# A change to a kernel

A Trainium2 kernel in raw Bass. Each change is traced through the code before it is run; then its result is given, and at the end why.

## The inputs

From the reference program:

~~~python
D_MODEL = 1024
BATCH = 1
SEQ = 256
DEPTH = 1
HEAD_DIM = 64
SCALE = HEAD_DIM ** -0.5
NEG_INF = -1e30
EPS = 1e-6
A_GROUPS = ((128, 1), (512, 4), (2048, 16))
A_HEADS_PER_GROUP = 4
A_HEADS = A_HEADS_PER_GROUP * len(A_GROUPS)
A_WIDTH = A_HEADS * HEAD_DIM
A_OUT = A_HEADS_PER_GROUP * HEAD_DIM
A_BLOCK = max(w // d for w, d in A_GROUPS)
LRU_WIDTH = D_MODEL // 2
LRU_BLOCKS = 8
LRU_BLOCK_DIM = LRU_WIDTH // LRU_BLOCKS
CONV_WIDTH = 4
LRU_C = 8.0
C_HEADS = 8
C_WIDTH = C_HEADS * HEAD_DIM
MOBA_BLOCK = 256
MOBA_TOPK = 3
MOBA_Q_CHUNK = 32
REL_BUCKETS = 32
REL_MAX_DIST = 2048
REL_HEADS = A_HEADS + C_HEADS
FFN_HIDDEN = -(-8 * D_MODEL // (3 * 256)) * 256
IN_SIZES = (A_WIDTH, A_WIDTH, A_WIDTH, LRU_WIDTH, LRU_WIDTH, C_WIDTH, C_WIDTH, C_WIDTH, 3 * D_MODEL)
IN_COLS = sum(IN_SIZES)
DEPTH_2 = 2
ROPE_THETA = 10000.0
Q_BLOCK = 128
A_HEADS_2 = 8
A_KV_HEADS = 2
A_WINDOW = 128
B_HEADS = 4
IDX_HEADS = 4
IDX_DIM = 64
IDX_TOPK_MAX = 256
C_HEADS_2 = 4
C_NOPE = 64
def setup_inputs(seed=0):
    out = dict(first_inputs(seed))
    for name, value in second_inputs(seed + 1).items():
        if name != "x":
            out[name + "_2"] = value
    return out
def setup_inputs(seed=0):
    import zlib
    import numpy as np
    out = dict(_drawn_inputs(seed))
    spreads = {}
    factors = {'lru_ba': 8.0,
     'lru_bx': 6.514,
     'attn_sinks_2': 5.63,
     'c_q_norm_g_2': 4.216,
     'c_kv_norm_g_2': 8.0}
    for name, (base, spread) in spreads.items():
        noise = np.random.default_rng([zlib.crc32(name.encode()), seed]).standard_normal(out[name].shape)
        drawn = base * np.exp(spread * noise) if base else spread * noise
        out[name] = jnp.asarray(drawn.astype(out[name].dtype))
    for name, factor in factors.items():
        out[name] = (out[name] * factor).astype(out[name].dtype)
    return out
~~~

## The kernel

This version passes the check below. Parts that the changes do not touch are left out, as marked.

~~~python
import math
from contextlib import ExitStack
import numpy as np
import concourse.bass as bass
from concourse import mybir
F32 = mybir.dt.float32
F32R = mybir.dt.float32r
ALU = mybir.AluOpType
ACT = mybir.ActivationFunctionType
AX = mybir.AxisListType
P = 128
S = 256
TT = S // P
D = 1024
KD = D // P
# ... lines 16 to 29 left out
IN2 = 1892
N_EXP, D_EXP = 16, 256
IDX_HEADS = 4
IDX_W_SCALE = (4 * 64) ** -0.5
IDX_TOPK = 64
C2_SCALE = 96 ** -0.5
ALPHA = (2 * LAYERS) ** 0.25
EPS_LN = 1e-5
C_QR, C_KVR = 256, 128
AQ, AK, AV, BQ, BK, BV, IQ, IK, IW, CQ, CKV, CKR = 0, 512, 640, 768, 1024, 1088, 1152, 1408, 1472, 1476, 1732, 1860
TW = 2048
def both_halves(tile):
    return [(tile, 0), (tile, 1)]
COL_TILES = [0, 3, 1, 4] + both_halves(6) + [2, 5, 8] + list(range(9, 16)) + both_halves(17) + [16]
GATE_PAIRS = 6
COL_TILES += [x for p in range(GATE_PAIRS) for x in both_halves(19 + 2 * p)]
N_COL = len(COL_TILES)
HALVES_DONE = [n for n, x in enumerate(COL_TILES) if isinstance(x, tuple) and x[1]]
G_NOW = GATE_PAIRS - 1
T_PA, T_PB, T_PC, T_WO = 31, 32, 34, 36
# ... lines 50 to 57 stand in the diff
N_RUN = len(MOE_SEQ)
GROUP_BANK = (0, 1, 0)
Y_PLACE = (1, 3, 2)
PUT_AT = 5
DOWN_BANKS = (4, 6)
GU_BANKS = (0, 1)
PAIR_BANK = 3
PAIR_IN_AFTER = {("A", 1): (0, 0), ("B", 1): (0, 1), ("A", 2): (0, 2), ("D", 0): (0, 3),
                 ("B", 2): (1, 0), ("D", 1): (1, 1), ("B", 4): (1, 2), ("D", 2): (1, 3)}
PAIR_OUT_AFTER = {("D", 8): (0, 0), ("B", 10): (0, 1), ("D", 9): (1, 0), ("B", 11): (1, 1)}
PAIR_TURN_AT = (2, 4)
PAIR_LAST = 11
def wide(e):
    return e < 4
def first_product(p):
    return sum(2 if wide(e) else 1 for e in MOE_SEQ[:p])
def run_begins(p):
    return p == 0 or (wide(MOE_SEQ[p]), MOE_SEQ[p] // 4) != (wide(MOE_SEQ[p - 1]), MOE_SEQ[p - 1] // 4)
def run_ends(p):
    return p == N_RUN - 1 or run_begins(p + 1)
# ... lines 78 to 80 left out
def moe_order():
    order, turned, paired, pair_in = [], {}, {}, {}
    def split_tiles():
        return sum(kind in "ABD" for kind, e, part in order)
    def add(kind, e):
        order.extend((kind, e, part) for part in range(parts_of(kind, e)))
        if (kind, e) in PAIR_IN_AFTER:
            order.append(("P",) + PAIR_IN_AFTER[kind, e])
            if order[-1][2] == 3:
                pair_in[split_tiles() - 1] = order[-1][1]
        if (kind, e) in PAIR_OUT_AFTER:
            order.append(("Q",) + PAIR_OUT_AFTER[kind, e])
    for p in range(N_RUN):
        add("A", MOE_SEQ[p])
        if p >= 2:
            add("D", MOE_SEQ[p - 2])
        if p >= 1:
            turned[split_tiles() - 1] = p - 1
        add("B", MOE_SEQ[p])
        if p in PAIR_TURN_AT:
            paired[split_tiles() - 1] = PAIR_TURN_AT.index(p)
    add("D", MOE_SEQ[N_RUN - 2])
    turned[split_tiles() - 1] = N_RUN - 1
    add("D", MOE_SEQ[N_RUN - 1])
    return order, turned, paired, pair_in
RAW_ORDER, TURN_AFTER, PAIR_TURN_AFTER, PAIR_IN_DONE = moe_order()
# ... lines 107 to 113 stand in the diff
def moe_used(l, kind, e):
    return moe_tile(l, kind, e, parts_of(kind, e) - 1) + 1
def pair_tile(l, kind, x, i):
    return l * len(PAIR_ORDER) + PAIR_ORDER.index((kind, x, i))
def raw_sequence():
    at, pair_at = {}, {}
    seq = []
    def add(slot, transfers, table, n):
        table[n] = len(seq)
        seq.append((slot, transfers, table is pair_at, n))
    for n in range(T_L):
        add(n % 3, 1, at, n)
    for l in range(LAYERS):
        for j in range(J_MOE):
            n = T_L + l * L_TILES + j
            add(n % 3, 1, at, n)
        for i, (kind, e, part) in enumerate(RAW_ORDER):
            if kind in "PQ":
                add(i % RAW, 4 if kind == "P" else 2, pair_at, pair_tile(l, kind, e, part))
            else:
                add(i % RAW, 1 if kind == "D" else 2, at, moe_tile(l, kind, e, part))
# ... lines 135 to 207 left out
class Chain:
    def __init__(self, eng, sem, base=0, per=0, turn=0):
        self.eng, self.sem, self.base, self.per, self.turn, self.n = eng, sem, base, per, turn, 0
    def __call__(self, ins, apart=None):
        self.n += 1
        ins.then_inc(self.sem, 1)
        if apart:
            apart(self.eng, self.sem, self.turn * self.per + (self.base + self.n))
        else:
            self.wait()
    def wait(self):
        self.eng.wait_ge(self.sem, self.turn * self.per + (self.base + self.n))
def build(nc, I, out):
    with ExitStack() as ctx:
# ... lines 222 to 228 left out
        raw = sb("raw", [P, 3, TW])
        whi = sb("whi", [P, 3, TW], F32R)
        wlo = sb("wlo", [P, 3, TW], F32R)
# ... lines 232 to 237 left out
        x_tok = sb("x_tok", [P, TT, D])
# ... lines 239 to 261 left out
        gates = carve(R1, TT, 3 * D)
# ... lines 263 to 267 left out
        merged = carve(R2, TT, D)
# ... lines 269 to 277 left out
        xn1 = carve(R3 + 16, TT, D)
# ... lines 279 to 300 left out
        g_fin = carve(o1, D)
        ln_g = carve(o1 + 3328, D)
        ln_b = carve(o1 + 4352, D)
        mix_tok = carve(o1 + 5376, TT, D)
# ... lines 305 to 326 left out
        more_sums = carve(m1 + 440 + TW + 38, 8, 2)
# ... lines 328 to 331 left out
        key_sb = carve(m1 + 440 + TW, 8)
        sorted_key = carve(m1 + 440 + TW + 8, 8)
        above = carve(m1 + 440 + TW + 16, 4, 4)
        rank = carve(m1 + 440 + TW + 32, 4)
        gsl_pair = carve(m1 + 440 + TW + 36, 2)
# ... lines 337 to 341 left out
        raw_more = [carve(m1 + 440, TW), carve(2 * KD * SLOTS, TW), carve(2 * KD * SLOTS + TW, TW)]
# ... lines 343 to 401 left out
        hi_made, lo_made, tile_used = sem("hi_made"), sem("lo_made"), sem("tile_used")
# ... lines 403 to 487 left out
        def unit_layer(i):
            kind = "A" if i < 6 else "C" if i < 9 else "B"
            c = i if kind == "A" else (i - 6) % 3
            late = 4 if kind == "A" else 2
            two = 1 if c < late else 2
            t, w, j0 = (1, S, c) if c < late else (0, P, 2 * (c - late))
            if kind == "A":
# ... lines 495 to 506 left out
            if kind == "B":
# ... lines 508 to 511 left out
            if kind == "A":
# ... lines 513 to 531 left out
        def _(sp):
            def room(i):
# ... lines 534 to 536 left out
                elif n >= 0:
# ... lines 538 to 550 left out
            for t in range(TT):
                sp.dma_start(x_tok[:, t, :], I["x"][0, t * P:(t + 1) * P, :]).then_inc(x_in[t], 16)
            for n, tile in enumerate(COL_TILES):
                if isinstance(tile, tuple):
                    load(n, 0, TW, w_in[:, 4 * tile[1]:4 * tile[1] + 4, tile[0] * 256:tile[0] * 256 + 512])
                else:
                    load(n, 0, TW, w_in[:, :, tile * 256:(tile + 1) * 256])
            load(T_PA, 0, TW, I["p_a"][0].rearrange("(k p) c -> p k c", p=P))
            for j in range(2):
                load(T_PB + j, 0, TW, I["p_b"][0].rearrange("(k p) c -> p k c", p=P)[:, :, j * 512:(j + 1) * 512])
            for j in range(2):
                load(T_PC + j, 0, TW, I["p_c"][0].rearrange("(k p) c -> p k c", p=P)[:, :, j * 512:(j + 1) * 512])
            for j in range(4):
                load(T_WO + j, 0, TW, I["w_out"][0].rearrange("(a k p) c -> a p k c", k=2, p=P)[j])
            w_gu = I["w_gu"][0].rearrange("(k p) c -> p k c", p=P)
            w_dn = I["w_down"][0].rearrange("(a k p) c -> a p k c", k=2, p=P)
            load(T_FFN, 0, TW, w_gu[:, :, 0:256])
            load(T_FFN + 1, 0, TW, w_gu[:, :, FFN:FFN + 256])
            with sp.Fori(1, FFN_E) as e:
                load(T_FFN - 1, e, TW, w_gu[:, :, bass.ds(e * 256, 256)])
                load(T_FFN, e, TW, w_gu[:, :, bass.ds(e * 256 + FFN, 256)])
                load(T_FFN + 1, e, TW, w_dn[e - 1])
            load(T_FFN + 3 * FFN_E - 1, 0, TW, w_dn[FFN_E - 1])
# ... lines 574 to 584 left out
            for l in range(LAYERS):
                t0 = T_L + l * L_TILES
# ... lines 587 to 590 left out
                for i, (j, c0, bank) in enumerate(L_SINGLES):
                    load(t0 + j, 0, TW, w_in2[l, :, :, c0:c0 + 256])
                    if i == 0:
                        load(t0 + J_UKV, 0, 512, I["w_ukv_2"][l])
                for j in range(4):
                    load(t0 + J_WO + j, 0, TW, w_o2[l * 4 + j])
# ... lines 597 to 612 left out
                def gate_up(e, half):
                    kind = "AB"[half]
                    kk = 4 // parts_of(kind, e)
                    for part in range(parts_of(kind, e)):
                        load_gate_up(moe_tile(l, kind, e, part), row(e), 4 * half + kk * part, kk)
                def down(e):
                    c = D // parts_of("D", e)
                    for part in range(parts_of("D", e)):
                        load(moe_tile(l, "D", e, part), 0, 2 * c, w_d[row(e)][:, :, part * c:(part + 1) * c])
# ... lines 622 to 639 left out
                for p, e in enumerate(MOE_SEQ):
                    gate_up(e, 0)
                    pair_tiles("A", e)
                    if p >= 2:
                        down(MOE_SEQ[p - 2])
                        pair_tiles("D", MOE_SEQ[p - 2])
                    gate_up(e, 1)
                    pair_tiles("B", e)
# ... lines 648 to 651 left out
            sp.dma_start(rows[:, 0, :], x_tok[:, 0, :]).then_inc(out_done, 16)
            for half in range(2):
                cols = slice(half * 512, half * 512 + 512)
                sp.wait_ge(tok_ready, 8 * LAYERS - 1 + half)
                sp.dma_start(rows[:, 1, cols], x_tok[:, 1, cols]).then_inc(out_done, 16)
# ... lines 657 to 764 left out
        def _(pe):
            link = Chain(pe, pe_seq)
            def tile_ready(c, v=0):
                pe.wait_ge(lo_made, v * 3 + (c + 1))
# ... lines 769 to 772 left out
            def cols_tile(c, v, bank, n, rows, parts=(0, 1)):
                tile_ready(c, v)
# ... lines 775 to 777 left out
                for part in parts:
# ... lines 779 to 787 left out
                if parts[-1] == 1:
                    last.then_inc(tile_used, 1)
            def down_tile(c, v, hi, lo, first, last=0):
                tile_ready(c, v)
# ... lines 792 to 800 left out
                if not last:
# ... lines 802 to 804 left out
                    x.then_inc(tile_used, 1)
# ... lines 806 to 811 left out
                if last == 1:
                    rows(1, 1, (0,))
                    turn_early(last, 1, 0)
                    rows(1, 1, (1,)).then_inc(tile_used, 1)
                else:
                    rows(1, 1).then_inc(tile_used, 1)
            def turn_early(nth, t, half):
                pe.wait_ge(x_added, 4 * nth - 4 + 2 * t + half + 1)
                for k in range(4 * half, 4 * half + 4):
                    x = pe.transpose(early_at(t, k), x_tok[:, t, k * P:(k + 1) * P], ident)
                x.then_inc(early_full, 1)
            def turn(src, t, before, by_four=False, first_bank=0, halves=(0, 1)):
                for half in halves:
                    pe.wait_ge(tok_ready, before + 2 * t + half + 1)
                    for i in range(4):
                        k = 4 * half + i
                        cols = src[:, t, half * 512:half * 512 + 512].rearrange("p (d j) -> p j d", j=4)[:, i, :] if by_four else \
                            src[:, t, k * P:(k + 1) * P]
                        x = pe.transpose(ps[:, first_bank + 2 * t + half, i * P:(i + 1) * P], cols, ident)
                    x.then_inc(tr_full, 1)
# ... lines 832 to 849 left out
            def keep_warm(bank, n, rows=idle_rows):
                for _ in range(n):
                    pe.matmul(ps[:, bank, :].rearrange("p (a b) -> p a b", a=2), rows[:, 0, 0:P], rows, start=True, stop=True)
# ... lines 853 to 878 left out
            keep_warm(3, 12)
# ... lines 880 to 882 left out
            keep_warm(3, 6)
            for t in range(TT):
                pe.wait_ge(diag_set, t + 1)
                for k in range(KD):
                    o = ps[:, 4 + k // 2, (k % 2) * S + t * P:(k % 2) * S + (t + 1) * P]
                    x = pe.matmul(o, x_tok[:, t, k * P:(k + 1) * P], diag[:, t, :], start=True, stop=True)
                    if t == TT - 1 and k % 2:
                        x.then_inc(k_full, 1)
            def both_tile(c, v, bank, parts=(0, 1)):
                tile_ready(c, v)
                wh = whi[:, c % 3, :].rearrange("p (k c) -> p k c", k=KD)
                wl = wlo[:, c % 3, :].rearrange("p (k c) -> p k c", k=KD)
                for part in parts:
# ... lines 896 to 903 left out
                if parts[-1] == 1:
                    x.then_inc(tile_used, 1)
# ... lines 906 to 923 left out
            def first_gate(c):
# ... lines 925 to 951 left out
                x.then_inc(tile_used, 1)
            def rows_half(s, t):
# ... lines 954 to 962 left out
                if t:
                    x.then_inc(tile_used, 1)
            for s in range(N_COL):
# ... lines 966 to 978 left out
                elif paired:
                    tile_ready(s)
# ... lines 981 to 1043 left out
            tile_ready(T_PA)
            project(T_PA, 2, 2, 0, 1)
            pe.wait_ge(ring_free, N_COL)
            project(T_PA, 0, 2, 0, 0).then_inc(tile_used, 1)
            pe.wait_ge(hb_lo, 1)
            for j in range(2):
                tile_ready(T_PB + j)
                project(T_PB + j, 4 + 2 * j, 4, 2, 0)
                project(T_PB + j, 5 + 2 * j, 4, 2, 1).then_inc(tile_used, 1)
            pe.wait_ge(p_read, 1)
            for j in range(2):
                tile_ready(T_PC + j)
# ... lines 1056 to 1058 left out
                project(T_PC + j, 2 * j + 1, 4, 6, 1).then_inc(tile_used, 1)
# ... lines 1060 to 1092 left out
            for l in range(LAYERS):
                v = l * (L_TILES // 3)
                lk = link
                def half_columns(q, half, t, each=None, rounded=None, remainders=None):
                    w = L_PAIRS[q][1]
                    n = T_L + 3 * v + 2 * q + half
# ... lines 1099 to 1109 left out
                        k = 4 * half + i
                        pe.matmul(o, act_hi[:, k, m], wh[:, i, :], start=k == 0, stop=False)
                        pe.matmul(o, act_hi[:, k, m], wl[:, i, :], start=False, stop=False)
                    remainders()
                    for i in range(4):
                        k = 4 * half + i
                        x = pe.matmul(o, act_lo[:, k, m], wh[:, i, :], start=False, stop=k == KD - 1)
                    return x
                if l == 0:
                    for t in range(TT):
                        for half in range(2):
                            tile_ready(T_L + half)
                            x = half_columns(0, half, t, lambda k: pe.wait_ge(early_lo, 2 * KD + KD * t + k + 1))
                            if t:
                                x.then_inc(tile_used, 1)
                            elif half == 0:
                                turn_early(2, 1, 0)
                                turn_early(2, 1, 1)
                        if t == 0:
# ... lines 1129 to 1146 stand in the diff
                    x.then_inc(tb_full, 1)
                def tb_wait(b):
                    pe.wait_ge(tb_free, l * 9 + b)
                def pairs(c0, n):
                    return [h[:, t, c0 + i * P:c0 + (i + 1) * P] for i in range(n) for t in range(TT)]
                def doubled(which):
                    return [twice[which][:, t, :] for t in range(TT)]
                def pair_columns(q, half, t):
                    if half == 0:
                        pe.wait_ge(ring_free, l * 8 + (N_COL + 2 * q - 1 + t))
                    tile_ready(T_L + 2 * q + half, v)
                    x = half_columns(q, half, t)
                    if half and t == 0:
                        x.then_inc(cols_half, 1)
                    if t == 1:
                        x.then_inc(tile_used, 1)
                def columns(i, parts=(0, 1)):
                    j, c0, bank = L_SINGLES[i]
                    if parts[0] == 0:
                        pe.wait_ge(ring_free, l * 8 + (N_COL + 5 + i))
                    cols_tile(T_L + j, v, bank, 256, True, parts)
                def up_queries():
                    pe.wait_ge(idx_relu, l + 1)
                    pe.wait_ge(cn_lo, l + 1)
                    tile_ready(T_L + J_UQ, v)
                    s = (T_L + J_UQ) % 3
# ... lines 1173 to 1178 left out
                    x.then_inc(tile_used, 1)
                def up_keys():
                    tile_ready(T_L + J_UKV, v)
                    s = (T_L + J_UKV) % 3
# ... lines 1183 to 1185 left out
                    x.then_inc(tile_used, 1)
# ... lines 1187 to 1239 left out
                def out_part(j, t, halves=(0, 1)):
                    n = T_L + J_WO + j
                    tile_ready(n, v)
# ... lines 1243 to 1252 left out
                    if t == 1 and halves[-1] == 1:
                        x.then_inc(tile_used, 1)
                def route(t, half, products):
                    n = T_L + J_RT
# ... lines 1257 to 1265 left out
                for i in range(U_PER + 3):
# ... lines 1267 to 1277 left out
                    if i in WARM:
                        keep_warm(2 if i == 1 else 3, WARM[i])
# ... lines 1280 to 1298 left out
                turn(x_tok, 0, l * 8, True)
                keep_warm(5, 6)
                tile_ready(T_L + J_RT, v)
                pe.wait_ge(tr_lo, l * 12 + 5)
                route(0, 0, (0, 1, 2))
                keep_warm(5, 4)
                turn(x_tok, 1, l * 8, True)
# ... lines 1306 to 1312 left out
                x.then_inc(tile_used, 1)
# ... lines 1314 to 1319 left out
                keep_warm(7, 6)
# ... lines 1321 to 1327 left out
                keep_warm(7, 6)
# ... lines 1329 to 1346 left out
                def half_hidden(kind, p):
                    e = MOE_SEQ[p]
                    parts = parts_of(kind, e)
                    kk = 4 // parts
                    xs_hi, xs_lo = (act_hi, act_lo) if wide(e) else (xg_hi, xg_lo)
                    for part in range(parts):
                        n = moe_tile(l, kind, e, part)
                        tile_ready(n)
                        wh = whi[:, n % 3, 0:TW // parts].rearrange("p (two k c) -> p two k c", two=2, k=kk)
                        wl = wlo[:, n % 3, 0:TW // parts].rearrange("p (two k c) -> p two k c", two=2, k=kk)
                        k0 = (0 if kind == "A" else 4) + part * kk
                        for i, q in enumerate((0, 1) if wide(e) else (e // 4 - 1,)):
                            j = first_product(p) + i
                            if kind == "A" and part == 0 and j < 2:
                                pe.wait_ge(xg_l, l * KD + j + 1)
                            if kind == "A" and part == 0 and j >= 2:
# ... lines 1363 to 1368 left out
                            if kind == "B" and wide(e) and i == 0 and part == parts - 1:
                                x.then_inc(m_gu, 1)
                        x.then_inc(tile_used, 1)
# ... lines 1372 to 1422 left out
                def down(p):
                    e = MOE_SEQ[p]
                    parts = parts_of("D", e)
                    first, last = run_begins(p), run_ends(p)
                    for part in range(parts):
                        n = moe_tile(l, "D", e, part)
                        tile_ready(n)
                        if part == 0:
                            pe.wait_ge(m_lo2, l * N_RUN + p + 1)
                        wh = whi[:, n % 3, 0:TW // parts].rearrange("p (c d) -> p c d", c=2)
                        wl = wlo[:, n % 3, 0:TW // parts].rearrange("p (c d) -> p c d", c=2)
                        for q in range(2 if wide(e) else 1):
# ... lines 1435 to 1437 left out
                            for half in range(part, 2 // parts + part):
# ... lines 1439 to 1442 left out
                            if p in FLUSH and q == 0 and part == parts - 1:
                                x.then_inc(row_done, 1)
                        x.then_inc(tile_used, 1)
# ... lines 1446 to 1452 left out
                def last_down(t, half):
                    n = moe_tile(l, "D", MOE_SEQ[N_RUN - 1])
# ... lines 1455 to 1461 left out
                for p in range(N_RUN):
                    half_hidden("A", p)
                    pair_tiles("A", MOE_SEQ[p])
                    if p >= 2:
# ... lines 1466 to 1468 left out
                        pair_tiles("D", MOE_SEQ[p - 2])
                    if p >= 1:
                        turn_hidden(p - 1)
                    half_hidden("B", p)
                    if p == 0:
                        gather_gates()
                    pair_tiles("B", MOE_SEQ[p])
# ... lines 1476 to 1492 left out
                tile_ready(moe_tile(l, "D", MOE_SEQ[N_RUN - 1]))
# ... lines 1494 to 1499 left out
                last_down(1, 1).then_inc(tile_used, 1)
        @block.scalar
        def _(act):
            link = Chain(act, act_seq)
            def split_hi(c, v=0, n=TW):
                if isinstance(v, int):
                    act.wait_ge(raw_in[raw_slot(c + 3 * v)], landed(c + 3 * v))
                else:
                    act.wait_ge(raw_in[c % 3], v * 16 + 16 * (c // 3 + 1))
                if not (isinstance(v, int) and c + 3 * v < 3):
                    act.wait_ge(tile_used, v * 3 + (c - 2))
                act.activation(whi[:, c % 3, 0:n], raw_of(c, v)[:, 0:n], ACT.Copy).then_inc(hi_made, 1)
            def turned_hi(n, dst, first_bank):
                for t in range(TT):
                    for half in range(2):
                        act.wait_ge(tr_full, n * 4 + (2 * t + half + 1))
                        act.activation(dst[:, 4 * half:4 * half + 4, t * P:(t + 1) * P],
                                       ps[:, first_bank + 2 * t + half, :].rearrange("p (k c) -> p k c", k=4), ACT.Copy).then_inc(tr_hi, 1)
            def exps(u, n):
# ... lines 1519 to 1527 left out
                if u.get("kind") == "A":
# ... lines 1529 to 1540 left out
            for t in range(TT):
                act.wait_ge(x_in[t], 16)
                act.activation(xn1[:, t, :], x_tok[:, t, :], ACT.Square,
                               accum_out=squares[:, t:t + 1]).then_inc(sq_sum, 1)
            split_hi(0)
# ... lines 1546 to 1551 left out
            def sum_squares(nth):
                for t in range(TT):
                    for half in range(2):
                        act.wait_ge(x_added, 4 * nth - 4 + 2 * t + half + 1)
                        act.activation(squared[2 * t + half], x_tok[:, t, half * 512:half * 512 + 512], ACT.Square,
# ... lines 1557 to 1563 left out
            split_hi(1)
            def evac_rows(s, t):
                ct = COL_TILES[s][0]
                if t:
                    act.wait_ge(tile_used, s + 1)
# ... lines 1569 to 1572 left out
                elif ct == 17:
                    dst = vc[:, t, :]
                else:
# ... lines 1576 to 1578 left out
                    dst = gates[:, t, c:c + 512]
                act.activation(dst, ps[:, (s - 1 + t) % 2, :], ACT.Sigmoid if ct == 19 + 2 * G_NOW else ACT.Copy).then_inc(ring_free, 1)
            def evac(s):
# ... lines 1582 to 1586 left out
                act.wait_ge(tile_used, s + 1)
# ... lines 1588 to 1590 left out
                elif ct < 6:
                    dst = ka[:, 2 * (ct - 3):2 * (ct - 3) + 2, :]
                elif ct < 9:
                    dst = va[:, :, (ct - 6) * 256:(ct - 5) * 256]
                elif ct < 11:
# ... lines 1596 to 1599 left out
                elif ct < 13:
                    dst = gb[:, 2 * (ct - 11):2 * (ct - 11) + 2, :]
                elif ct < 15:
                    dst = qc[:, 2 * (ct - 13):2 * (ct - 13) + 2, :]
                elif ct < 17:
# ... lines 1605 to 1609 left out
            for s in range(N_COL):
# ... lines 1611 to 1636 left out
                split_hi(s + 2)
# ... lines 1638 to 1658 left out
                if s in (29, 30):
                    if s == 29:
                        act.wait_ge(ring_free, 29)
                    g = gates[:, s - 29, 0:G_NOW * 512]
# ... lines 1663 to 1666 left out
            for n in range(T_PA + 2, T_WO):
                split_hi(n)
            split_hi(T_WO)
            split_hi(T_WO + 1)
# ... lines 1671 to 1674 left out
            split_hi(T_WO + 2)
            split_hi(T_WO + 3)
            split_hi(T_FFN)
            split_hi(T_FFN + 1)
# ... lines 1679 to 1682 left out
            def experts(c0, v0, count):
# ... lines 1684 to 1688 left out
                def hidden(e, c, v, dst=hid_hi):
                    act.wait_ge(t_ready, e + 1)
                    if c is not None:
                        act.wait_ge(tile_used, v * 3 + (c + 1))
                    act.activation(dst, f_t.rearrange("p (a b) -> p a b", a=2), ACT.Copy).then_inc(hid_h, 1)
                split_hi(c0 + 2, v0)
                split_hi(c0 + 3, v0)
                silu(0, c0, v0)
                hidden(0, None, 0)
                split_hi(c0 + 4, v0)
                split_hi(c0 + 5, v0)
                silu(1, c0 + 2, v0)
                split_hi(c0 + 6, v0)
                def body(e, last):
                    hidden(e - 1, c0 - 2, v0 + e)
                    split_hi(c0 + 1, v0 + e)
                    split_hi(c0 + 2, v0 + e)
                    silu(e, c0 - 1, v0 + e)
                    if not last:
                        split_hi(c0 + 3, v0 + e)
# ... lines 1709 to 1711 left out
                split_hi(T_L)
                hidden(count - 1, None, 0, hid2_hi)
            experts(T_FFN, 0, FFN_E)
            for l in range(LAYERS):
                v = l * (L_TILES // 3)
                if l == 0:
                    split_hi(T_L + 1)
# ... lines 1719 to 1728 left out
                def evac_pair(q, t):
                    if t == 0:
                        act.wait_ge(cols_half, l * 3 + q + 1)
                    else:
                        act.wait_ge(tile_used, l * L_TILES + (T_L + 2 * q + 2))
# ... lines 1734 to 1739 left out
                def evac_single(i):
                    j, c0, bank = L_SINGLES[i]
                    act.wait_ge(tile_used, l * L_TILES + (T_L + j + 1))
# ... lines 1743 to 1754 left out
                def split(j):
                    split_hi(T_L + j, v, L_SIZES.get(j, TW))
                one = lambda x: x.rearrange("p (a b) -> p a b", a=1)
                split(2)
                if l == 0:
                    act.wait_ge(rstd_ready, 6)
                    evac_pair(0, 0)
                    split(3)
                else:
                    split(3)
# ... lines 1765 to 1771 left out
                split(4)
                block_out(0, [(iq_t, 0, 4), (one(ik_t), 4, 2)])
                split(5)
# ... lines 1775 to 1784 left out
                split(6)
# ... lines 1786 to 1791 left out
                split(7)
# ... lines 1793 to 1799 left out
                split(8)
                act.wait_ge(tile_used, l * L_TILES + (T_L + J_UQ + 1))
                for t in range(TT):
                    act.activation(q_c[:, t, :], ps[:, 4 + t, 0:384], ACT.Copy).then_inc(ukv_sb, 1)
                split(9)
                evac_single(0)
                split(10)
                act.wait_ge(tile_used, l * L_TILES + (T_L + J_UKV + 1))
# ... lines 1808 to 1810 left out
                split(11)
# ... lines 1812 to 1820 left out
                for i in range(U_PER + 2):
# ... lines 1822 to 1833 left out
                    if i == 5:
                        split(12)
# ... lines 1836 to 1838 left out
                for j in range(13, 15):
                    split(j)
                for t in range(TT):
# ... lines 1842 to 1845 left out
                    if t == 0:
                        act.activation(by_rows(xt_hi, t), by_fours(x_tok, t), ACT.Copy).then_inc(xt_h, 1)
                act.wait_ge(tile_used, l * L_TILES + (T_L + J_RT + 1))
                act.activation(gt_sb, ps[0:16, 4, 0:S], ACT.Exp, scale=-1.0).then_inc(rt_exp, 1)
                act.activation(by_rows(xt_hi, 1), by_fours(x_tok, 1), ACT.Copy).then_inc(xt_h, 1)
                act.wait_ge(rt_exp, l + 1)
                act.activation(rt[2][0:16, 0, 0:1], gt_sb[:, 0:1], ACT.Silu)
                def split(kind, e):
                    for part in range(parts_of(kind, e)):
                        split_hi(moe_tile(l, kind, e, part), 0, TW // parts_of(kind, e))
                def gathered(k):
                    act.wait_ge(xg_full, l * KD + k + 1)
                    act.activation(xg_pairs[:, k, :], ps[:, k, 2 * P:2 * P + 64], ACT.Copy)
                    act.activation(xg_hi[:, k, 0:2 * P], ps[:, k, 0:2 * P], ACT.Copy).then_inc(xg_h, 1)
                def silu(p):
                    e = MOE_SEQ[p]
                    for q in range(2 if wide(e) else 1):
# ... lines 1863 to 1865 left out
                        else:
                            act.wait_ge(tile_used, moe_used(l, "B", e))
                        act.activation(silu_at[j % 2], ps[:, GU_BANKS[j % 2], 0:256], ACT.Silu).then_inc(m_silu, 1)
                def hidden(p):
                    act.wait_ge(m_turned, l * N_RUN + p + 1)
                    n = 2 if wide(MOE_SEQ[p]) else 1
                    act.activation(hs_hi[:, 0:n, :, :].rearrange("p s c q -> p (s c q)"), ps[:, 2, 0:n * 256], ACT.Copy)\
                        .then_inc(m_hi2, 1)
                def silu_pair(x):
                    act.wait_ge(pair_used, pair_tile(l, "P", x, 3) + 1)
                    act.activation(pair_silu_at, ps[:, PAIR_BANK, 0:256], ACT.Silu).then_inc(pair_silu, 1)
                def hidden_pair(x):
                    act.wait_ge(pair_turned, l * 2 + x + 1)
                    act.activation(hidden_pairs[:, x, :, :].rearrange("p c q -> p (c q)"), ps[:, 2, 0:256], ACT.Copy).then_inc(pair_hidden, 1)
                def out_rows(g):
                    b = DOWN_BANKS[GROUP_BANK[g]]
                    if g == 2:
                        act.wait_ge(pair_used, pair_tile(l, "Q", 1, 1) + 1)
                    else:
                        act.wait_ge(tile_used, moe_used(l, "D", 4 * g + 7))
                    act.activation(xg_hi[:, :, g * P:(g + 1) * P], banks(b, b + 2).rearrange("p (k d) -> p k d", d=P),
                                   ACT.Copy).then_inc(y_hi, 1)
# ... lines 1888 to 1896 stand in the diff
                        silu(0)
                    if kind == "B" and e != MOE_SEQ[0]:
                        silu(MOE_SEQ.index(e))
                    if n < len(MOE_ORDER):
                        split_hi(T_L + l * L_TILES + J_MOE + n, 0, TW // parts_of(*MOE_ORDER[n][0:2]))
                    if kind == "D" and MOE_SEQ.index(e) in GROUP_END:
                        out_rows(e // 4 - 1)
                    if n - 3 in PAIR_IN_DONE:
                        silu_pair(PAIR_IN_DONE[n - 3])
                    if (kind, e) == ("B", PAIR_LAST):
                        out_rows(2)
                    if n - 3 in TURN_AFTER:
                        hidden(TURN_AFTER[n - 3])
                    if n - 3 in PAIR_TURN_AFTER:
                        hidden_pair(PAIR_TURN_AFTER[n - 3])
                    if (kind, e) == ("B", MOE_SEQ[PUT_AT]):
                        act.wait_ge(putt_full, l + 1)
                        act.activation(put_t[:, 0:3, :], banks(6, 8)[:, 0:768].rearrange("p (q t) -> p q t", q=3), ACT.Copy)\
                            .then_inc(putt_sb, 1)
                if l < LAYERS - 1:
                    split_hi(T_L, v + L_TILES // 3)
                    split_hi(T_L + 1, v + L_TILES // 3)
        @block.vector
        def _(dve):
            link = Chain(dve, dve_seq)
            def split_lo(c, v=0, n=TW):
# ... lines 1923 to 1925 left out
            def stats(lk, t, half):
                lk(dve.bn_stats(st[:, t, 6 * half:6 * half + 6], x_tok[:, t, half * 512:half * 512 + 512]))
# ... lines 1928 to 1933 left out
            def turned_lo_half(n, t, half, first_bank=0):
                dve.wait_ge(tr_hi, n * 4 + (2 * t + half + 1))
                a = (slice(None), slice(4 * half, 4 * half + 4), slice(t * P, (t + 1) * P))
                dve.tensor_tensor(act_lo[a], ps[:, first_bank + 2 * t + half, :].rearrange("p (k c) -> p k c", k=4), act_hi[a].bitcast(F32),
# ... lines 1938 to 1940 left out
            def logits(u, n, lk):
# ... lines 1942 to 1954 left out
                if u.get("kind") == "A":
# ... lines 1956 to 1962 left out
            def outs(u, n, lk):
# ... lines 1964 to 1966 left out
                if u.get("kind") == "A":
# ... lines 1968 to 1977 left out
            for t in range(TT):
                dve.wait_ge(sq_sum, t + 1)
                dve.tensor_scalar(var[:, t:t + 1], squares[:, t:t + 1], 1.0 / D, EPS_RMS, ALU.mult, ALU.add).then_inc(var_ready, 1)
# ... lines 1981 to 2076 left out
            dve.wait_ge(tile_used, T_PA + 1)
            dve.wait_ge(g_sig, 2)
            dve.wait_ge(ring_free, N_COL)
            dve.tensor_tensor(merged, banks(0, 4).rearrange("p (t d) -> p t d", t=TT), gates[:, :, 0:D], ALU.mult)\
                .then_inc(p_read, 1)
            dve.wait_ge(p_read, 1)
            for i, (c, b0) in enumerate(((T_PB, 4), (T_PB + 1, 6), (T_PC, 0), (T_PC + 1, 2))):
                split_lo(T_PB + 2 + i)
                dve.wait_ge(tile_used, c + 1)
                half = i % 2
                g = gates[:, :, D + 512 * i:D + 512 * i + 512]
# ... lines 2088 to 2100 left out
            def early_sums(used, nth, rest):
                def add(t, half):
                    dve.wait_ge(*((tile_used, used) if t and half else (early_out, 3 * nth - 2 + 2 * t + half)))
                    x = x_tok[:, t, half_of(half)]
# ... lines 2105 to 2115 left out
                def mean_square(t):
                    dve.wait_ge(sq_sum, 4 * nth - 2 + 2 * t + 2)
                    link(dve.tensor_tensor(var[:, t:t + 1], squares[:, 2 * t:2 * t + 1], squares[:, 2 * t + 1:2 * t + 2], ALU.add))
                    dve.tensor_scalar(var[:, t:t + 1], var[:, t:t + 1], 1.0 / D, EPS_RMS, ALU.mult, ALU.add).then_inc(var_ready, 1)
# ... lines 2120 to 2137 left out
            def experts(c0, v0, count):
# ... lines 2139 to 2141 left out
                def gate(e, c, v):
                    dve.wait_ge(tile_used, v * 3 + (c + 1))
# ... lines 2144 to 2150 left out
                def product(e, c, v):
                    dve.wait_ge(tile_used, v * 3 + (c + 1))
# ... lines 2153 to 2193 left out
                split_lo(T_L)
                hidden(count - 1, hid2_hi, hid2_lo)
            experts(T_FFN, 0, FFN_E)
            early_sums(T_L, 2, lambda: split_lo(T_L + 1))
            def layer(l, last):
                v = l * (L_TILES // 3)
                lk = link
                def split(j):
                    split_lo(T_L + j, v, L_SIZES.get(j, TW))
# ... lines 2203 to 2214 left out
                split(2)
                idx_rope(0)
                split(3)
# ... lines 2218 to 2221 left out
                split(4)
                split(5)
# ... lines 2224 to 2241 left out
                split(6)
# ... lines 2243 to 2250 left out
                split(7)
                strike_out(3)
                split(8)
                split(9)
# ... lines 2255 to 2268 left out
                for i in range(U_PER + 3):
# ... lines 2270 to 2275 left out
                    if i == 5:
                        split(10)
                    if i == U_PER:
                        mix_turned(0)
                    if i == U_PER + 1:
                        split(11)
                split(12)
                mix_turned(1)
                if l == 0:
                    dve.wait_ge(g_in, 16)
                    for t in range(TT):
                        lk(dve.scalar_tensor_tensor(out=x_tok[:, t, :], in0=x_tok[:, t, :], scalar=rstd[:, t:t + 1], in1=g_fin,
                                                    op0=ALU.mult, op1=ALU.mult))
                split(13)
                def layer_norm(t, parts=2, only=None):
                    for part in range(parts) if only is None else only:
                        c = slice(part * D // parts, (part + 1) * D // parts)
                        lk(dve.scalar_tensor_tensor(out=x_tok[:, t, c], in0=x_tok[:, t, c], scalar=mv[:, t, 0:1], in1=ln_g[:, c],
                                                    op0=ALU.subtract, op1=ALU.mult))
                        dve.scalar_tensor_tensor(out=x_tok[:, t, c], in0=x_tok[:, t, c], scalar=rstd[:, t:t + 1], in1=ln_b[:, c],
                                                 op0=ALU.mult, op1=ALU.add).then_inc(tok_ready, 2 // parts)
                def add_scaled(t, half, bank):
                    x = x_tok[:, t, half_of(half)]
                    return dve.scalar_tensor_tensor(out=x, in0=x, scalar=ALPHA, in1=ps[:, bank + half, :], op0=ALU.mult, op1=ALU.add)
                def add_plain(t, half, bank):
                    x = x_tok[:, t, half_of(half)]
                    return dve.tensor_tensor(x, x, ps[:, bank + half, :], ALU.add)
                for t in range(TT):
                    for half in range(2):
                        if t and half:
                            dve.wait_ge(tile_used, l * L_TILES + (T_L + J_WO + 4))
# ... lines 2307 to 2311 left out
                    if t == 0:
                        split(14)
# ... lines 2314 to 2321 left out
                def rest_of(t, halves):
                    dve.wait_ge(xt_h, l * 2 + t + 1)
                    dve.tensor_tensor(by_rows(xt_lo, t)[:, halves, :, :], by_fours(x_tok, t)[:, halves, :, :],
# ... lines 2325 to 2359 left out
                lk(dve.tensor_tensor(place, place, one_g, ALU.mult))
                lk(dve.tensor_reduce(pos, place, AX.X, ALU.add))
                for t in range(TT):
                    ins = dve.tensor_scalar(put[:, t, :], cst[:, C_SLOT:C_SLOT + SLOTS], pos[:, t:t + 1], None, ALU.is_equal)
                ins.then_inc(put_ready, 1)
                for t in range(TT):
                    rest_of(t, slice(1, 2))
                dve.tensor_scalar(inside, pos, 4.0 * S, None, ALU.is_lt)
                beaten(flat(bi), 8, ALU.is_gt)
                lk(over(8, cnt8, ALU.add))
                def gates():
                    g3 = flat(gates_t).rearrange("p (g k) -> p g k", k=4)
                    lk(dve.scalar_tensor_tensor(out=g3, in0=cnt8.rearrange("p (g k) -> p g k", k=4), scalar=1.5,
                                                in1=spread(flat(one_g), 2, 4), op0=ALU.is_lt, op1=ALU.mult))
                    lk(dve.tensor_tensor(gates_t, gates_t, sc, ALU.mult))
                    lk(dve.tensor_reduce(rs[:, 0:2], gates_t, AX.X, ALU.add))
                    lk(dve.reciprocal(rs[:, 0:2], rs[:, 0:2]))
                    lk(dve.tensor_tensor(gates_t, gates_t, spread(rs[:, 0:2], 2, N_EXP), ALU.mult))
                    lk(dve.tensor_reduce(g4, gates_t.rearrange("p t (g k) -> p t k g", k=4), AX.X, ALU.add))
                    dve.tensor_copy(g4_hi, g4).then_inc(g4_h, 1)
# ... lines 2380 to 2386 stand in the diff
                    dve.wait_ge(xg_h, l * KD + k + 1)
                    dve.tensor_tensor(xg_lo[:, k, 0:2 * P], ps[:, k, 0:2 * P], xg_hi[:, k, 0:2 * P].bitcast(F32), ALU.subtract).then_inc(xg_l, 1)
                def product(p):
                    e = MOE_SEQ[p]
                    for i, q in enumerate((0, 1) if wide(e) else (e // 4 + 1,)):
                        j = first_product(p) + i
                        dve.wait_ge(m_silu, l * 16 + j + 1)
                        dve.scalar_tensor_tensor(out=prod_at[j % 2], in0=ps[:, GU_BANKS[j % 2], 256:512],
                                                 scalar=gsl[:, q, e % 4:e % 4 + 1], in1=silu_at[j % 2],
                                                 op0=ALU.mult, op1=ALU.mult).then_inc(m_prod, 1)
                def hidden(p):
                    dve.wait_ge(m_hi2, l * N_RUN + p + 1)
                    n = 2 if wide(MOE_SEQ[p]) else 1
                    w = lambda x: x[:, 0:n, :, :].rearrange("p s c q -> p (s c q)")
                    dve.tensor_tensor(w(hs_lo), ps[:, 2, 0:n * 256], w(hs_hi).bitcast(F32), ALU.subtract).then_inc(m_lo2, 1)
                def product_pair(x):
                    dve.wait_ge(pair_silu, l * 2 + x + 1)
                    dve.scalar_tensor_tensor(out=pair_prod_at, in0=ps[:, PAIR_BANK, 256:512], scalar=gsl_pair[:, x:x + 1],
                                             in1=pair_silu_at, op0=ALU.mult, op1=ALU.mult).then_inc(pair_prod, 1)
# ... lines 2406 to 2408 left out
                    dve.wait_ge(y_hi, l * 3 + Y_PLACE[g])
                    dve.tensor_tensor(xg_lo[:, :, m], banks(b, b + 2).rearrange("p (k d) -> p k d", d=P),
                                      xg_hi[:, :, m].bitcast(F32), ALU.subtract).then_inc(y_lo, 1)
                def flush(p):
                    add = add_scaled if p == FLUSH[0] else add_plain
                    for t in range(TT):
                        if t:
                            dve.wait_ge(tile_used, moe_used(l, "D", MOE_SEQ[p]))
                        else:
                            dve.wait_ge(row_done, l * len(FLUSH) + FLUSH.index(p) + 1)
                        add(t, 0, DOWN_BANKS[t])
                        add(t, 1, DOWN_BANKS[t]).then_inc(flushed, 1)
                def gathered_gates():
                    dve.wait_ge(gsl_full, l + 1)
                    dve.tensor_reduce(gsl[:, 2:5, :], ps[:, KD - 1, SLOTS:SLOTS + 24].rearrange("p (q two k) -> p q k two", q=3, two=2),
                                      AX.X, ALU.add).then_inc(gsl_sb, 1)
                    dve.wait_ge(gsl_sb, l * 3 + 1)
                    for b in range(2):
                        dve.tensor_copy(gsl_pair[64 * b:64 * b + 64, :], gsl[64 * b:64 * b + 64, 4, :].rearrange("p (x b) -> p x b", b=2)[:, :, b])\
                            .then_inc(gsl_sb, 1)
# ... lines 2429 to 2440 stand in the diff
                        product(0)
                        gathered_gates()
                    if kind == "B" and e != MOE_SEQ[0]:
                        product(MOE_SEQ.index(e))
                    if n < len(MOE_ORDER):
                        split_lo(T_L + l * L_TILES + J_MOE + n, 0, TW // parts_of(*MOE_ORDER[n][0:2]))
                    if kind == "D" and MOE_SEQ.index(e) in GROUP_END:
                        out_rows(e // 4 - 1)
                    if n - 3 in PAIR_IN_DONE:
                        product_pair(PAIR_IN_DONE[n - 3])
                    if (kind, e) == ("B", PAIR_LAST):
                        out_rows(2)
                    if n - 3 in TURN_AFTER:
                        hidden(TURN_AFTER[n - 3])
                    if kind == "D" and MOE_SEQ.index(e) in FLUSH and part == parts_of("D", e) - 1:
                        flush(MOE_SEQ.index(e))
                if not last:
                    split_lo(T_L, v + L_TILES // 3)
                def add_out(t, half):
                    if t and half:
                        dve.wait_ge(tile_used, moe_used(l, "D", MOE_SEQ[N_RUN - 1]))
# ... lines 2462 to 2481 left out
                if not last:
                    turned_lo_half(l * 3 + 2, 1, 0, 2)
                    split_lo(T_L + 1, v + L_TILES // 3)
# ... lines 2485 to 2491 left out
def kernel(**inputs):
# ... lines 2493 to 2502 left out
    out = nc.dram_tensor("out_0", (1, S, D), F32, kind="ExternalOutput").ap()
# ... lines 2504 to 2506 left out
~~~

## The check

Each version is built for the chip and then run in the instruction-level simulator with its race detector on. The run must end, and the outputs must be finite and agree with the reference within bounds. A version can fail by a data race, a semaphore race, a deadlock, NaN or inf, wrong values, a read of memory that it has not written, or a refusal by the build. The simulator fills memory that was never written with NaN and refuses most reads of bytes that still belong to an earlier tile.

## Change 1, to the kernel above

~~~diff
--- before.py
+++ after.py
@@ -50,8 +50,8 @@
 T_FFN = 40
 FFN_E = FFN // 256
 T_L = T_FFN + 3 * FFN_E
-L_TILES = 54
-PARTS = {("A", 0): 2, ("B", 0): 2, ("D", 0): 2}
+L_TILES = 57
+PARTS = {("A", 0): 4, ("B", 0): 4}
 def parts_of(kind, e):
     return PARTS.get((kind, e), 1)
 MOE_SEQ = [0, 1, 2, 4, 5, 6, 7, 8, 9, 10, 11, 3]
@@ -107,7 +107,7 @@
 MOE_ORDER = [key for key in RAW_ORDER if key[0] in "ABD"]
 PAIR_ORDER = [key for key in RAW_ORDER if key[0] in "PQ"]
 MOE_AT = {key: n for n, key in enumerate(MOE_ORDER)}
-FIRST_LOOP = MOE_AT["B", 0, 1] + 1
+FIRST_LOOP = MOE_AT["B", 0, parts_of("B", 0) - 1] + 1
 RAW = 6
 def moe_tile(l, kind, e, part=0):
     return T_L + l * L_TILES + J_MOE + MOE_AT[kind, e, part]
@@ -1129,18 +1129,16 @@
                             x.then_inc(cols_half, 1)
                 else:
                     keep_warm(2, 4)
-                    turn(x_tok, 0, l * 8 - 4, first_bank=2)
-                    for half in range(2):
-                        tile_ready(T_L + half, v)
-                        for t in range(TT):
-                            if t and half == 0:
-                                keep_warm(4, 2)
-                                turn(x_tok, t, l * 8 - 4, first_bank=2)
+                    for t in range(TT):
+                        turn(x_tok, t, l * 8 - 4, first_bank=2)
+                        for half in range(2):
+                            tile_ready(T_L + half, v)
                             x = half_columns(0, half, t, None, lambda: pe.wait_ge(tr_hi, l * 12 + 2 * t + half - 3),
                                              lambda: pe.wait_ge(tr_lo, l * 12 + 2 * t + half - 3))
-                            if half and t == 0:
+                            if t:
+                                x.then_inc(tile_used, 1)
+                            elif half:
                                 x.then_inc(cols_half, 1)
-                        x.then_inc(tile_used, 1)
                 def turns(items, b0=2, k=P):
                     for b, src in enumerate(items):
                         x = pe.transpose(banks(b0, b0 + 2)[0:k, b * P:(b + 1) * P], src, ident)
@@ -1888,9 +1886,10 @@
                 gathered(0)
                 gathered(1)
                 split("A", MOE_SEQ[0])
-                split("B", MOE_SEQ[0])
-                for k in range(2, KD):
-                    gathered(k)
+                for part in range(4):
+                    split_hi(moe_tile(l, "B", MOE_SEQ[0], part), 0, TW // 4)
+                    for k in range(2 * part + 2, min(2 * part + 4, KD)):
+                        gathered(k)
                 for n in range(FIRST_LOOP, len(MOE_ORDER) + 3):
                     kind, e, part = MOE_ORDER[n - 3]
                     if n == MOE_AT["B", MOE_SEQ[1], 0]:
@@ -2380,7 +2379,7 @@
                     dve.wait_ge(g4_h, l + 1)
                     dve.tensor_tensor(g4_lo, g4, g4_hi.bitcast(F32), ALU.subtract).then_inc(g4_l, 1)
                     lk(dve.tensor_tensor(gsl[:, 0:TT, :], g4, spread(inside, 2, 4), ALU.mult))
-                def split(kind, e, parts=(0, 1)):
+                def split(kind, e, parts):
                     for part in parts:
                         split_lo(moe_tile(l, kind, e, part), 0, TW // parts_of(kind, e))
                 def gathered(k):
@@ -2429,12 +2428,13 @@
                     dve.wait_ge(gsl_sb, l * 3 + 3)
                 gathered(0)
                 gathered(1)
-                split("A", MOE_SEQ[0])
-                split("B", MOE_SEQ[0], (0,))
-                gates()
-                split("B", MOE_SEQ[0], (1,))
-                for k in range(2, KD):
-                    gathered(k)
+                split("A", MOE_SEQ[0], range(4))
+                for part in range(4):
+                    split("B", MOE_SEQ[0], (part,))
+                    for k in range(2 * part + 2, min(2 * part + 4, KD)):
+                        gathered(k)
+                    if part == 0:
+                        gates()
                 for n in range(FIRST_LOOP, len(MOE_ORDER) + 3):
                     kind, e, part = MOE_ORDER[n - 3]
                     if n == MOE_AT["B", MOE_SEQ[1], 0]:
~~~

### Trace

1. Hunks in order.
- Constants: `L_TILES` 54 to 57. `PARTS` gives A0 and B0 four parts, and D0 one part.
- `FIRST_LOOP` follows the part count of B0.
- PE, layers after the first: the order of `turn`, `half_columns`, `tile_used` and `cols_half` for pair 0 changes. PSUM banks 2 to 5 receive the turns, and tiles T_L and T_L+1 are read.
- ACT: the splits of B0 are interleaved with `gathered(k)`.
- DVE `split`: the default for `parts` is gone.
- DVE: the same interleaving, with `gates()` after part 0 of B0.

2. Counts. `MOE_SEQ` holds 12 experts, so there are 36 tiles plus extra parts. Before: 36+3 = 39, and 54-39 = 15. After: A0 and B0 add 3 each, giving 42, and 57-42 = 15. `J_MOE` is thus consistent with 15 in both versions. 57 divides by 3, so `v = l * 19` keeps `v*3` equal to `l*57`, and the slot arithmetic `n % 3` holds. FFN is 2816, so FFN_E = 11 and T_L = 73.

3. Shapes with four parts. `kk = 4 // parts` is 1, and `TW // parts` is 512 = 2*1*256, which fits the rearrange `(two k c)`. `k0` runs 0,1,2,3 for A and 4..7 for B, so all eight k appear. D0 with one part has c = 1024 and `range(0, 2)`, the form D1 already uses. These operands stay legal.

4. Loop start. `MOE_ORDER` is A0 at 0..3, B0 at 4..7, A1 at 8, B1 at 9, A2 at 10, D0 at 11, B2 at 12. `FIRST_LOOP` = 8, so the first trip has n = 8 and `MOE_ORDER[5]` = B0 part 1, and it splits tile 8. At n = 9 `product(0)` and `silu(0)` run before tile 9 is split. Does A1 on PE need something that comes later? It needs lo of tile 8, made on the n = 8 trip. The smallest key of `TURN_AFTER` is 8, met at n = 11. A middle trip, n = 14, sees D0, splits tile 14 and then does the pair and `hidden(1)`; PE reaches D0 with the `m_lo2` of n = 11. The last trip has n = 44 and `MOE_ORDER[41]`, the last D3. No tile is skipped.

5. Interleaved gathers. Part 0 takes k = 2,3; part 1 takes 4,5; part 2 takes 6,7; part 3 takes `range(8, 8)`, which is empty. ACT and DVE follow the same k order. Could splitting A0 part 3 block? It reuses the slot of part 0, so ACT waits for PE's use of part 0, whose waits `xg_l >= l*KD + j + 1` with j = 0,1 are met by `gathered(0)` and `gathered(1)`, issued earlier. Expert 0 is wide and reads `act_hi`/`act_lo`, so the later gathers do not hold it. Every DVE call of `split(kind, e, ...)` shown passes its parts.

6. Raw slots. Entries per layer go from 51 to 54, and `i % RAW` starts again at 0. Entry 3 (slot 3) is now A0 part 3, split before `gates()`. The guard for the first use of `raw_more` is in left-out lines, so this cannot be decided here.

7. The PE hunk, first trip of l = 1 (v = 19). The new order is: `turn(x_tok, 0, 4)`; `tile_ready(T_L, 19)`; half 0 of t = 0; `tile_ready(T_L + 1, 19)`; half 1 of t = 0; only then `turn(x_tok, 1, 4)`. The second ready wait is `lo_made >= 57 + 75 = 132`. The old order did half 0 of t = 0, then `turn` of t = 1, and only later waited for tile T_L+1.

8. Who raises `lo_made` to 132? It counts tiles in order, and tile T_L+1 of layer 1 is the 132nd. At the end of layer 0 DVE has `split_lo(T_L, v + L_TILES // 3)`, the 131st, and after the layer's norm:
`turned_lo_half(l * 3 + 2, 1, 0, 2)`
`split_lo(T_L + 1, v + L_TILES // 3)`.
The first of these waits `tr_hi >= n*4 + (2*t + half + 1)` = 8 + 3 = 11. The DVE queue is strict FIFO according to the Trainium skill's TensorE page, so the split stays behind that wait.

9. Who raises `tr_hi` to 11? ACT's `turned_hi` does, after `tr_full >= n*4 + 3` = 11. PE's `turn` increments `tr_full` once per half. With n = 2 the base is 8, turn of t = 0 gives 9 and 10, and 11 comes from half 0 of `turn(x_tok, 1, ...)`. PE has not issued that turn: it stands at `tile_ready(T_L + 1, 19)`.

10. Can another increment break the cycle? The base agrees with PE's own wait, `l*12 + 2*t + half - 3` = 9 for t = 0, half 0, so the turns of t = 0 end at 10. No other source supplies the 11th count early: the next turns of `x_tok` are those with `l * 8`, later in PE's program. `turn_early` increments `early_full`, a different semaphore. For `lo_made`, no later DVE split can pass the blocked queue. The cycle is PE waits DVE's 132nd split, DVE waits ACT's 11th turned half, ACT waits PE's turn of t = 1. It exists on every schedule. `DEPTH_2 = 2` and the `if l < LAYERS - 1` code give a second layer, so the branch is traced.

11. Remaining parts of that hunk. `tile_used` still rises twice in tile order, `cols_half` once, and each t finishes its accumulation before the next. The dropped `keep_warm` carries no semaphore. Only the placement of the second turn matters.

12. Weighing. The tile counts, parts and gather interleaving hold in the printed lines; the slot-guard question stays open and less certain. The three-engine cycle at the start of layer 1 is certain and stops the run before any output of that layer. The forecast is a deadlock.

Verdict before the run: it deadlocks (chance of passing: 3 in 100).

### Result

The version deadlocked.

~~~text
DeadlockException: Deadlock detected!
simulate(): machine quiescent with 18 timeline(s) still parked — deadlock:
  core 0 I-1399: parked on SemWait { wait: SyncWait { sync_type: semaphore, id: 109, ant_name: Some("ring_free"), wait_mode: sem_ge_imm, wait_value: Some(43), wait_reg: None }, receive_overhead_ns: 35 }
  core 0 I-5278: parked on SemWait { wait: SyncWait { sync_type: semaphore, id: 107, ant_name: Some("lo_made"), wait_mode: sem_ge_imm, wait_value: Some(132), wait_reg: None }, receive_overhead_ns: 12 }
  core 0 I-745: parked on SemWait { wait: SyncWait { sync_type: semaphore, id: 107, ant_name: Some("lo_made"), wait_mode: sem_ge_imm, wait_value: Some(132), wait_reg: None }, receive_overhead_ns: 0 }
  core 0 I-7837: parked on SemWait { wait: SyncWait { sync_type: semaphore, id: 116, ant_name: Some("tr_full"), wait_mode: sem_ge_imm, wait_value: Some(11), wait_reg: None }, receive_overhead_ns: 8 }
[cut]
~~~

## Trying a fix

Steps 7 to 10 hold. One of the two `lo_made` 132 waits is PE's `tile_ready(T_L + 1, v)`; `tr_full` 11 is ACT's wait for row 1. The `ring_free` owner is unprinted, and the list is cut. Raising 132 before DVE's `tr_hi` wait keeps PE's new order.

~~~diff
--- before.py
+++ after.py
@@ -2481,6 +2481,6 @@
                 layer_norm(1)
                 if not last:
+                    split_lo(T_L + 1, v + L_TILES // 3)
                     turned_lo_half(l * 3 + 2, 1, 0, 2)
-                    split_lo(T_L + 1, v + L_TILES // 3)
                     turned_lo_half(l * 3 + 2, 1, 1, 2)
             for l in range(LAYERS):
~~~

The split needs ACT's `split_hi(T_L + 1, ...)`, which waits for `tile_used` 129, an earlier tile of layer 0. PE can then finish row 0 and turn row 1, which releases ACT and DVE. No count changes. The remaining risk is left-out code: the remainder of row 0, half 1 must already be made, and the raw slots and the banks of the columns must suit the new order. Both look likely, so a pass is expected. Chance of passing: 85 in 100.

The patched version passed the check.

The run confirms that the swap ends the cycle and that both layers finish with agreeing values; the patched version was not run on a chip. It cures the fault and keeps the change whole. It gives up some freedom on DVE: the remainder of row 1, half 0 now queues behind the split. PE could be mended instead by issuing the t = 1 turn before `tile_ready(T_L + 1, v)`. The one pass covers all hunks together and proves none alone.

## Why change 1 failed

The rule is that a wait on an in-order queue holds everything printed after it, so a producer must not stand behind a wait whose release needs its own product. The Trainium skill's TensorE page gives ACT and DVE strict FIFO queues; that order and the code's semaphore values decide the case.

Before the change, PE issued the turn of t = 1 after the first half of t = 0 and waited for tile T_L+1 only later. DVE's order of `turned_lo_half` before `split_lo` was safe for that reason. A chip running the same waits would hang too (not run).

The trace in hindsight. Steps 7 to 10 decided it and hold. Step 6 left the `raw_more` guard open because its lines are left out; the patched version keeps the four-part tiles and the 54 entries per layer and passes, so the simulator finds no fault there. The same pass covers the gather interleaving of step 5, where PE's own gather lines are not printed. The trace named no second fault, and the runs showed none.

To carry over. When a reordering on one engine moves a wait ahead of another instruction, follow the producer that the wait needs on its in-order queue and check whether it or an instruction before it waits, directly or through other engines, for the instruction now issued later.
